# A change to a kernel

A Trainium2 kernel in Tile. Each change is traced through the code before it is run; then its result is given, and at the end why.

## The inputs

From the reference program:

~~~python
D_MODEL = 1024
BATCH = 1
SEQ = 256
DEPTH = 1
A_HEADS = 8
A_KV_HEADS = 2
A_HEAD_DIM = 64
IDX_HEADS = 8
IDX_DIM = 64
TOPK_MAX = 256
B_HEADS = 8
B_HEAD_DIM = 64
A_WIDTH = A_HEADS * A_HEAD_DIM
B_WIDTH = B_HEADS * B_HEAD_DIM
MIX_WIDTH = A_WIDTH + B_WIDTH
A_KV_WIDTH = A_KV_HEADS * A_HEAD_DIM
IDX_Q_WIDTH = IDX_HEADS * IDX_DIM
IN_SPLITS = (A_WIDTH, A_KV_WIDTH, A_KV_WIDTH, IDX_Q_WIDTH, IDX_DIM, IDX_HEADS,
             B_WIDTH, B_WIDTH, B_WIDTH, B_HEADS)
IN_COLS = sum(IN_SPLITS)
Q_BLOCK = 128
N_GROUPS = 4
EXPERTS_PER_GROUP = 8
N_EXPERTS = N_GROUPS * EXPERTS_PER_GROUP
TOPK_EXPERT = 2
D_FF_EXPERT = D_MODEL // 4
N_MOD = 6
EPS = 1e-6
HG_HEADS = 4
HG_KDIM = 128
HG_VDIM = 128
HG_WIDTH = HG_HEADS * HG_KDIM
CHUNK = 32
LRU_WIDTH = 512
LRU_BLOCKS = 8
LRU_BLOCK_DIM = LRU_WIDTH // LRU_BLOCKS
CONV_WIDTH = 4
LRU_C = 8.0
D_MIX = HG_WIDTH + LRU_WIDTH
D_IN = 4 * HG_WIDTH + 2 * LRU_WIDTH
D_FF = -(-8 * D_MODEL // (3 * 256)) * 256
def setup_inputs(seed=0):
    out = dict(first_inputs(seed))
    for name, value in second_inputs(seed + 1).items():
        if name != "x":
            out[name + "_2"] = value
    return out
def setup_inputs(seed=0):
    import zlib
    import numpy as np
    out = dict(_drawn_inputs(seed))
    spreads = {}
    factors = {'g_mix': 2.753,
     'g_out_a': 8.0,
     'g_out_b': 8.0,
     'g_ffn': 7.174,
     'b_group': 8.0,
     'b_router': 8.0,
     'g_final': 15.637,
     'mix_norm_w_2': 3.579,
     'hg_norm_w_2': 24.143,
     'lru_ba_2': 55.975,
     'lru_bx_2': 40.81,
     'ffn_norm_w_2': 13.013,
     'final_norm_w_2': 7.468,
     'conv_b_2': 5.985}
    for name, (base, spread) in spreads.items():
        noise = np.random.default_rng([zlib.crc32(name.encode()), seed]).standard_normal(out[name].shape)
        drawn = base * np.exp(spread * noise) if base else spread * noise
        out[name] = __import__('jax').numpy.asarray(drawn.astype(out[name].dtype))
    for name, factor in factors.items():
        out[name] = (out[name] * factor).astype(out[name].dtype)
    return out
~~~

## The kernel

This version passes the check below. Parts that the changes do not touch are left out, as marked.

~~~python
from contextlib import ExitStack
import concourse.bass as bass
import concourse.tile as tile
from concourse import mybir
from concourse._compat import with_exitstack
FT = mybir.dt.float32
FR = mybir.dt.float32r
BF = mybir.dt.bfloat16
I32 = mybir.dt.int32
AF = mybir.ActivationFunctionType
OP = mybir.AluOpType
AX = mybir.AxisListType
PSUM = bass.MemoryType.PSUM
T = 256
D = 1024
EPS = 1e-6
NEG = -(2.0 ** 100)
GONE = -3.0e38
# ... lines 19 to 30 stand in the diff
    pe, act, dve, pool = nc.tensor, nc.scalar, nc.vector, nc.gpsimd
    def dram(name, off, ap):
        a = A[name]
        return bass.AP(tensor=a.tensor, offset=a.offset + off, ap=ap)
    const = ctx.enter_context(tc.tile_pool(name="const", bufs=1))
    raw = ctx.enter_context(tc.tile_pool(name="raw", bufs=RAW1))
    ps = ctx.enter_context(tc.tile_pool(name="ps", bufs=8, space=PSUM))
    small = ctx.enter_context(tc.tile_pool(name="small", bufs=2))
    def bank(shape, name):
        return ps.tile(shape, FT, name=name, tag="bank")
    RAW = 2048
    trickle = []
    def load(name, shape, *src):
        n = 1
        for s in shape:
            n *= s
        t = raw.tile([128, RAW], FT, name=name, tag="raw")
        v = t[:, :n]
        if len(shape) == 2:
            v = v.rearrange("p (a b) -> p a b", a=shape[0])
        for i, s_ in enumerate(src):
            n = shape[0] // len(src)
            tc.keep_in_program_order(nc.sync.dma_start(v[:, n * i:n * i + n] if len(src) > 1 else v, s_))
        for _ in range(2):
            if trickle:
                dst, src_ = trickle.pop(0)
                tc.keep_in_program_order(nc.sync.dma_start(dst, src_))
# ... lines 58 to 62 left out
    def held(ins):
        if holding:
            tc.keep_in_program_order(ins)
# ... lines 66 to 68 left out
    def hilo(hi, lo, src, eng=dve):
        held(act.activation(hi, src, AF.Copy))
        held(eng.tensor_tensor(lo, src, f32(hi), op=OP.subtract))
    def split(src, name, n, eng=dve):
        hi = spl.tile([128, 1024], FR, name=name + "h", tag="hi")[:, :n]
        lo = spl.tile([128, 1024], FR, name=name + "l", tag="lo")[:, :n]
        hilo(hi, lo, src, eng)
        return hi, lo
    def held_pe(ins):
        if len(holding) > 1:
            tc.keep_in_program_order(ins)
    def mm(o, lhsT, rhs, start, stop):
        held_pe(pe.matmul(o, lhsT, rhs, start=start, stop=stop, skip_group_check=True))
    def warm(n):
        if n:
            p = bank([128, 128], "p_warm")
            for _ in range(n):
                tc.keep_in_program_order(
                    pe.matmul(p, ident, ones, start=True, stop=True, skip_group_check=True))
# ... lines 88 to 94 left out
    act.dma_start(bcol, dram("b_ada", 0, [[8, 128], [D, 6], [1, 8]]))
# ... lines 96 to 98 left out
    def ada_piece(v):
        w = wada.setdefault(v, [])
        q = len(w)
        w.append(load(f"wada{v}_{q}", (2, D), dram("w_ada", 2 * q * 6 * D + v * D,
                                                   [[8 * 6 * D, 128], [6 * D, 2], [1, D]])))
    WIN = 2896
    def win_load(c0, n):
        return [load_cols(f"win{c0}_{k}", "w_in", WIN, c0, n, 4 * k, 4) for k in range(2)]
    xt = const.tile([128, 2, D], FT, name="xt")
    modrow = const.tile([128, 2, D], FT, name="modrow")
# ... lines 109 to 111 left out
    raw2 = pr2.enter_context(tc.tile_pool(name="raw2", bufs=RING.count(2)))
# ... lines 113 to 115 left out
    a0 = p1.enter_context(tc.tile_pool(name="a0", bufs=1, side="right"))
# ... lines 117 to 125 left out
    for _ in range(4):
        ada_piece(0)
    tc.keep_in_program_order(nc.sync.dma_start(xt, dram("x", 0, [[D, 128], [128 * D, 2], [1, D]])))
    for _ in range(4):
        ada_piece(1)
    def small_load(dst, src):
        trickle.append((dst, src))
# ... lines 133 to 152 left out
    small_load(wst[:, 1:5], dram("w_router", 0, [[64, 128], [8 * D, 4], [1, 64]]))
# ... lines 154 to 156 left out
    for half in range(2):
        small_load(modrow[32 * half:32 * half + 1, 0, 0:512],
                          dram("b_ada", 2 * D + 512 * half, [[D, 1], [1, 512]]))
    small_load(modrow[0:1, 1], dram("b_ada", 5 * D, [[D, 1], [1, D]]))
# ... lines 161 to 169 left out
    for name in 'bq bq bk 2 2 bk bv bv 3 5 aq kv 2 2 3 3 aq 3 5 5 5 4 4 4 4'.split():
        if name == "kv":
            w_kv = load_cols("wkv", "w_in", WIN, 512, 256, 0, 8)
        elif name in COLS:
            c0, n = COLS[name]
            k = len(later[name])
            later[name].append(load_cols(f"win{c0}_{k}", "w_in", WIN, c0, n, 4 * k, 4))
        else:
            ada_piece(int(name))
    wo = []
    def wob_load():
        for i in range(2):
            wo.append(load(f"wob{i}", (2, D), dram("w_out", (512 + 256 * i) * D,
                                                  [[D, 128], [128 * D, 2], [1, D]])))
    ORDER = [[4 * q + c for c in range(4)] for q in range(NEXP // 4)]
    loads = [(e, k) for u in ORDER for k in "gud" for e in u]
    W, last = {}, []
    def load_experts(n):
        for _ in range(n):
            if not loads:
                return
            i = len(W)
# ... lines 192 to 198 stand in the diff
            if k == "d" and e in ORDER[-1]:
                last.append((v, name, e))
                if len(last) == 4:
                    for o, w in LAST:
                        for v_, n_, e_ in last:
                            tc.keep_in_program_order(
                                nc.sync.dma_start(v_[:, :, o:o + w],
                                                  dram(n_, e_ * D * 256 + o, [[2048, 128], [D, 2], [1, w]])))
            else:
                tc.keep_in_program_order(
                    nc.sync.dma_start(v, dram(name, e * D * 256, [[2048, 128], [shape[1], shape[0]], [1, shape[1]]])))
            W[e, k] = v
    def woa_load():
        for i in range(2):
            w = raw.tile([128, RAW], FT, name=f"woa{i}", tag="raw")
            v = w[:, :2048].rearrange("p (a b) -> p a b", a=2)
            for g in range(2):
                tc.keep_in_program_order(
                    nc.sync.dma_start(v[64 * g:64 * g + 64],
                                      dram("w_out", (g * 256 + 2 * i * 64) * D, [[D, 64], [64 * D, 2], [1, D]])))
            wo.append(v)
    ident = const.tile([128, 128], FT, name="ident")
    pool.memset(ident, 1.0)
    pool.affine_select(ident, ident, pattern=[[-1, 128]], base=0, channel_multiplier=1,
                       compare_op=OP.is_equal, fill=0.0)
    ident_b = const.tile([128, 128], BF, name="ident_b")
    dve.tensor_copy(ident_b, ident)
# ... lines 226 to 235 left out
    for o in range(2):
        dve.tensor_copy(dup[:, 64 * o:64 * o + 64], ident[:80, 0:64])
    maskb = a1.tile([128, 128], BF, name="maskb")
# ... lines 239 to 241 left out
    negsel = a1.tile([128, 8, 128], BF, name="negsel")
# ... lines 243 to 249 left out
    ali = a1.tile([128, 8, T], BF, name="ali")
# ... lines 251 to 254 left out
    trib = const.tile([128, 128], BF, name="trib")
# ... lines 256 to 258 left out
    oneb = const.tile([128, 128], BF, name="oneb")
# ... lines 260 to 267 left out
    cs = const.tile([128, 8], FT, name="cs")
    dve.tensor_mul(cs, sg, c8)
    csr = a1.tile([128, 8, 32], FT, name="csr")
    dve.tensor_copy(csr, cs[:, :, None].to_broadcast([128, 8, 32]))
    modcol = const.tile([128, 4, 8], FT, name="modcol")
    def ada(v):
# ... lines 274 to 286 left out
        if row:
            m = modrow[:, v // 3]
            dve.tensor_tensor(part, p, m[:, 0:512], op=OP.add)
            for half in range(2):
                p = bank([128, 512], "p_row")
                mm(p, selh[:, half, :], part, True, True)
                act.activation(m[:, 512 * half:512 * half + 512], p, AF.Copy)
        else:
            act.activation(part, p, AF.Copy)
# ... lines 296 to 301 left out
    def gate_row():
        m = modrow[:, 1]
        for q in range(4):
            for jj in range(2):
                w = wada[5][q][:, jj]
                act.activation(w, w, AF.Copy, scale=cs[:, 2 * q + jj:2 * q + jj + 1])
                pool.tensor_tensor(m, m, w, op=OP.add)
            yield
    def gate_row_end():
        m = modrow[:, 1]
        b = [bank([128, 512], "p_row") for _ in range(2)]
        for half in range(2):
            mm(b[half], ones, m[:, 512 * half:512 * half + 512], True, True)
        for half in range(2):
            act.activation(m[:, 512 * half:512 * half + 512], b[half], AF.Copy)
# ... lines 317 to 321 left out
    def rstd_of(ssq, n, name, post=None):
        t = small.tile(list(ssq.shape), FT, name=name + "s", tag="ns")
        held(act.activation(t, ssq, AF.Sqrt, bias=epsc[:, 0:1], scale=1.0 / n))
        r = post if post is not None else small.tile(list(ssq.shape), FT, name=name + "r", tag="nr")
        dve.reciprocal(r, t)
        return r
    def sumsq(src, name, junk):
        s = small.tile([128, 1], FT, name=name)
        act.activation(junk, src, AF.Square, accum_out=s)
        return s
    def transpose_block(src, banks, t):
        for j in range(8):
            pe.transpose(banks[j // 2][:, j % 2, t * 128:t * 128 + 128], src[:, j::8], ident)
    def transposes(src, by_column=False):
        out_ = [bank([128, 2, T], "p_tr") for _ in range(4)]
        if by_column:
            for j in range(8):
                for t in range(2):
                    pe.transpose(out_[j // 2][:, j % 2, t * 128:t * 128 + 128], src[:, t, j::8], ident)
        else:
            for t in range(2):
                transpose_block(src[:, t], out_, t)
        return out_
    def scaled(banks, scale, bias, hi, lo, keep):
        for j in range(8):
            p = banks[j // 2][:, j % 2]
            sc = scale[:, j:j + 1]
            if bias is None:
                act.activation(hi[:, j], p, AF.Copy, scale=sc)
                dve.scalar_tensor_tensor(lo[:, j], p, sc, f32(hi[:, j]), op0=OP.mult, op1=OP.subtract)
            else:
# ... lines 353 to 355 left out
                (dve if j % 2 else pool).tensor_tensor(lo[:, j], full, f32(hi[:, j]), op=OP.subtract)
    xn = prob1.rearrange("p (t a) b -> p t (a b)", t=2)
    g0, g1 = ada(0), ada(1)
    for _ in g0:
        pass
    for t in range(2):
        r = rstd_of(sumsq(xt[:, t], "ss", xn[:, t]), D, "rs")
        dve.tensor_scalar(xn[:, t], xt[:, t], r, None, op0=OP.mult)
    next(g1)
    xTb = [bank([128, 2, T], "p_tr") for _ in range(4)]
# ... lines 366 to 368 left out
    for _ in g1:
# ... lines 370 to 383 left out
    cumR = a1.tile([128, T], BF, name="cumR")
# ... lines 385 to 389 left out
    def proj_fm(w, dst, scale, perm=False):
        banks = []
        for jp in range(4):
            def cut(jp=jp):
                src = w[jp // 2][:, 2 * (jp % 2):2 * (jp % 2) + 2, :]
                if not perm:
                    return split(src.rearrange("p a b -> p (a b)"), "wi", 1024)
                hi = spl.tile([128, 1024], FR, name="wih", tag="hi")
                lo = spl.tile([128, 1024], FR, name="wil", tag="lo")
                for jj in range(2):
                    v = [x[:, jj * 512:jj * 512 + 512].rearrange("p (r g d) -> p r g d", r=4, g=2)
                         for x in (hi, lo)]
                    hilo(v[0], v[1], src[:, jj].rearrange("p (g r d) -> p r g d", g=2, r=4))
                return hi, lo
            def prod(hi, lo, jp=jp):
                if jp == 0:
                    banks.extend(bank([128, 2, T], "p_w") for _ in range(2))
# ... lines 407 to 412 left out
                if jp == 3:
                    for b in range(2):
                        act.activation(dst[:, 2 * b:2 * b + 2], banks[b], AF.Copy, scale=scale)
            yield cut, prod
    def proj_ik():
# ... lines 418 to 423 left out
        def prod(hi, lo):
# ... lines 425 to 427 left out
            act.activation(ikw, p, AF.Copy)
        yield cut, prod
    def proj_bv():
        pvb = []
        for jp in range(4):
# ... lines 433 to 435 left out
            def prod(hi, lo, jp=jp):
                if jp == 0:
                    pvb.extend(bank([128, 512], "p_bv") for _ in range(2))
# ... lines 439 to 444 left out
                if jp == 3:
                    for t in range(2):
                        act.activation(bv[:, t], pvb[t], AF.Copy)
            yield cut, prod
    def proj_kv():
        pk = []
        for jq in range(2):
            def cut(jq=jq):
                return split(w_kv[:, 4 * jq:4 * jq + 4, :].rearrange("p a b -> p (a b)"), "wkv", 1024)
            def prod(hi, lo, jq=jq):
# ... lines 455 to 461 left out
                if jq == 1:
                    act.activation(akv, pk[0], AF.Copy)
            yield cut, prod
    trb, add_outs = [], []
    def turn_x(t):
        b = [bank([128, 4, 128], "p_tr") for _ in range(2)]
        for j in range(8):
            held_pe(pe.transpose(b[j // 4][:, j % 4], xt[:, t, j::8], ident))
# ... lines 470 to 478 left out
    def proj_out(part_, oh, ol, rs):
        acc, kept = [], []
        for r in range(4):
            def cut(r=r):
                return split(wo[2 * part_ + r // 2][:, r % 2], "wo", 1024)
            def prod(hi, lo, r=r):
                if r == 0:
                    acc.extend([bank([128, 512], "p_wo") for _ in range(2)] for _ in range(2))
# ... lines 487 to 513 left out
    def forget():
        p = bank([128, T], "p_dup")
        mm(p, dup, ikw, True, True)
        act.activation(ikT, p, AF.Copy)
        p = bank([128, 2, 80], "p_iwt")
        for t in range(2):
            pe.transpose(p[:, t], ikw[:, t * 128:t * 128 + 128], ident[:80, :80])
# ... lines 521 to 530 left out
        dve.scalar_tensor_tensor(lf, z, 0.0, na, op0=OP.min, op1=OP.subtract)
        yield
        p = bank([8, T], "p_lft")
        for t in range(2):
            pe.transpose(p[:, t * 128:t * 128 + 128], lf[:, t], ident)
# ... lines 536 to 539 left out
        dve.tensor_tensor(rest, cum, cumR[0:8], op=OP.subtract)
        dve.tensor_copy(cumR[32:40], rest)
        dve.tensor_tensor(cumR[64:72], rest, cumR[32:40], op=OP.subtract)
        yield
        p = bank([128, 2, 8], "p_cq")
        for t in range(2):
            pe.transpose(p[:, t], cum[:, t * 128:t * 128 + 128], ident[:8, :8])
# ... lines 547 to 549 left out
    def indexer(t):
# ... lines 551 to 557 left out
        rl = prob1 if t else a0.tile([128, 8, n], FT, name="rl", tag="P0")
        banks = [bank([128, hpb, n], "p_dot") for _ in range(nb)]
# ... lines 560 to 584 left out
        sb = a1.tile([128, n], BF, name=f"selb{t}")
# ... lines 586 to 588 left out
    def attn(kind, t):
# ... lines 590 to 593 left out
        if kind == "a" and t == 0:
            p = bank([128, 2, 128], "p_av")
            for t_ in range(2):
                pe.transpose(p[:, t_], akv[:, 1, t_ * 128:t_ * 128 + 128], ident)
            dve.tensor_copy(av, p)
        banks = [bank([128, hpb, n], "p_sc") for _ in range(nb)]
        for k in range(4):
            for o in range(2):
# ... lines 602 to 604 left out
                if kind == "a":
                    mm(d, aqT[rs_, k, ts], akv[rs_, 0, 0:n], True, False)
                    mm(d, ident_b, ali[:, i, T - n:], False, False)
                    mm(d, ident_b, sel[t], False, True)
                else:
                    mm(d, bqT[rs_, k, ts], bkT[rs_, k, 0:n], True, False)
                    mm(d, negsel[:, 2 * k + o], cumR[:, 0:n], False, False)
                    mm(d[:, ts], ident_b, maskb, False, True)
        P = prob1 if t else a0.tile([128, 8, n], FT, name=kind + "P", tag="P0")
# ... lines 614 to 617 left out
        for i, b in enumerate(banks):
            s = slice(i * hpb, (i + 1) * hpb)
            dve.tensor_reduce(mx[:, s], b, axis=AX.X, op=OP.max)
            if kind == "a":
                dve.tensor_scalar(bias[:, s], mx[:, s], -1.0, None, op0=OP.mult)
            else:
                s_ = cumq[:, t].rearrange("p o k -> p (o k)")[:, s]
                dve.tensor_tensor(mx[:, s], mx[:, s], s_, op=OP.add)
                dve.tensor_tensor(bias[:, s], s_, mx[:, s], op=OP.subtract)
            for k in range(hpb):
                h = i * hpb + k
                act.activation(P[:, h], b[:, k], AF.Exp, bias=bias[:, h:h + 1], accum_out=sm[:, h:h + 1])
            if t == 0 or i % 2:
                yield
        for g in range(2):
            g4 = slice(4 * g, 4 * g + 4)
            dve.reciprocal(rc[:, g4], sm[:, g4])
            dve.tensor_tensor(P[:, g4], P[:, g4], rc[:, g4, None].to_broadcast([128, 4, n]), op=OP.mult)
            yield
        PT = a1.tile([128, t + 1, 8, 128], FT, name=kind + "PT", tag="PT", bufs=1)
        for g in range(2):
            for kb in range(t + 1):
                b = bank([128, 4, 128], "p_pt")
                for i in range(4):
                    pe.transpose(b[:, i], P[:, 4 * g + i, kb * 128:kb * 128 + 128], ident)
                if kb or g:
                    act.activation(PT[:, kb, 4 * g:4 * g + 4], b, AF.Copy)
# ... lines 645 to 679 left out
    def tick(n):
# ... lines 681 to 687 left out
        for _ in range(n):
# ... lines 689 to 706 left out
    st = proj_fm(w_iq, iqT, 1.0)
# ... lines 708 to 711 left out
    def loads1():
        wob_load()
        woa_load()
        load_experts(len(RING) - RING.count(3))
        yield
    def turn_rows():
        p_rows = bank([128, 64], "p_rows")
        pe.transpose(p_rows, rows, ident[:64, :64])
# ... lines 720 to 728 left out
    def router_weights():
# ... lines 730 to 739 left out
        mm(p, rbb, ident[:36, :36], True, True)
# ... lines 741 to 744 left out
    work = {"i": st, "k": proj_ik(), "q": proj_fm(w_bq, bqT, 0.125), "b": proj_fm(w_bk, bkT, 1.0), "v": proj_bv(),
            "a": proj_fm(w_aq, aqT, 0.125, perm=True), "n": proj_kv(), "o": proj_out(0, obT, obL, rsb),
            "F": forget(), "X": indexer(1), "Y": indexer(0), "B": attn("b", 0), "C": attn("b", 1),
            "D": attn("a", 0), "E": attn("a", 1), "2": ada(2), "3": ada(3), "4": ada(4), "5": gate_row(),
            "G": gate_out(0), "H": gate_out(1), "T": turn_rows(), "W": loads1(), "R": rstd_b(), "S": rstd_a(),
            "Z": router_weights()}
    p_ = None
    for c in "iiqikqqFqXFXbbYYbbvY5TXXF22XY25XY5v5vYXYXv2BWBa2aaBYBnGB3BC33CCCC3BCanB3C!CR4D4D4D4E4DDDEoEHoEoDEoDEEESZpppp":
        if c == "!":
            flush()
        elif c == "p":
            if p_ is None:
                p_ = proj_out(1, *oa, rsa)
            main([next(p_)], 0)
        elif c.islower():
            main([next(work[c])], 0)
        else:
            next(work[c])
    assert all(next(g, None) is None for g in work.values())
    assert next(p_, None) is None
    flush()
    oaT, oaL = oa
    rbr = const_["rbr"]
# ... lines 768 to 773 stand in the diff
    iota1 = m1.tile([128, 2 * SLOTS], FT, name="iota1")
    pool.iota(iota1, pattern=[[1, 2 * SLOTS]], base=1, channel_multiplier=0,
              allow_small_or_imprecise_dtypes=True)
    gone = m1.tile([128, 2, NEXP], FT, name="gone", tag="gone")
    selb = m1.tile([128, 2, NEXP], BF, name="selb")
    pos1 = m1.tile([128, 2, NEXP], FT, name="pos1")
    rs2 = m1.tile([128, 2], FT, name="rs2")
    ss2 = m1.tile([128, 2, 2], FT, name="ss2")
    q2 = m1.tile([128, 2], FT, name="q2")
    gmx = m1.tile([128, 2], FT, name="gmx")
# ... lines 784 to 794 stand in the diff
    def square(t, half):
        held(act.activation(xn2[:, t, halves[half]], xt[:, t, halves[half]], AF.Square,
                            accum_out=ss2[:, t, half:half + 1]))
    def rstd(t, step):
        if step == 0:
            held(dve.tensor_scalar(q2[:, t:t + 1], ss2[:, t, 0:1], 1.0 / D, EPS, op0=OP.mult, op1=OP.add))
            held(act.activation(ss2[:, t, 1:2], ss2[:, t, 1:2], AF.Sqrt, bias=q2[:, t:t + 1], scale=1.0 / D))
        else:
            held(dve.reciprocal(rs2[:, t:t + 1], ss2[:, t, 1:2]))
    def normed(t):
        held(act.activation(xn2[:, t], xt[:, t], AF.Copy, scale=rs2[:, t:t + 1]))
    def turned(t, half):
        if half:
            held(act.activation(xh[t][1], trb[t][1], AF.Copy))
        else:
            held(dve.tensor_copy(xh[t][0], trb[t][0]))
    def logits(t):
        lgb[t] = bank([128, 36], "p_lg")
        for j in range(8):
            mm(lgb[t], xh[t][j // 4][:, j % 4], wr[:, j], j == 0, j == 7)
    def groups(t):
        l_ = lg[:, t]
        m_, f_, c_, d_ = gmx[:, t:t + 1], gfi[:, t:t + 1], gsel[:, t, 0], gsel[:, t, 1]
        held(dve.scalar_tensor_tensor(l_, lgb[t], rs2[:, t:t + 1], rbr, op0=OP.mult, op1=OP.add))
        held(dve.tensor_reduce(m_, l_[:, 0:4], axis=AX.X, op=OP.max))
        held(dve.scalar_tensor_tensor(c_, l_[:, 0:4], m_, rev, op0=OP.is_equal, op1=OP.mult))
        held(dve.tensor_reduce(f_, c_, axis=AX.X, op=OP.max))
        held(dve.tensor_scalar(d_, c_, f_, -2.0e38, op0=OP.not_equal, op1=OP.mult))
    def experts(t):
        held(dve.tensor_tensor(le32[:, t].rearrange("p (g e) -> p g e", g=4),
                               lg[:, t, 4:36].rearrange("p (g e) -> p g e", g=4),
                               gsel[:, t, 1, :, None].to_broadcast([128, 4, 8]), op=OP.add))
        held(dve.max(top[:, t], le32[:, t]))
        held(dve.tensor_copy(top2[:, t, 0:2], top[:, t, 0:2]))
        held(dve.match_replace(gone[:, t], top2[:, t], le32[:, t], GONE))
        held(dve.tensor_scalar(selb[:, t], gone[:, t], GONE, None, op0=OP.is_equal))
    def rank(t):
        if t:
            mm(pos_[:, 1], oneb, selb[:, 0], False, False)
        mm(pos_[:, t], trib, selb[:, t], t == 0, True)
    def places(t):
# ... lines 836 to 848 stand in the diff
    rstd(0, 0)
    rstd(0, 1)
    add_out(1, 0)
    turned(0, 0)
    normed(0)
    turned(0, 1)
    add_out(1, 1)
    logits(0)
    trb.append(turn_x(1))
    square(1, 0)
    square(1, 1)
    rstd(1, 0)
    groups(0)
    turned(1, 0)
    turned(1, 1)
    rstd(1, 1)
    normed(1)
    warm(5)
    logits(1)
    experts(0)
    rank(0)
    warm(3)
    places(0)
    gather_t(0)
    warm(2)
    groups(1)
    experts(1)
    rank(1)
    places(1)
    warm(0)
    gather_t(1)
# ... lines 880 to 897 stand in the diff
                j = 4 * jq + jj
                if jj % 2:
                    act.activation(xg[:, j], b[:, jj], AF.Identity, bias=bf_[:, j:j + 1], scale=af[:, j:j + 1])
                else:
                    dve.tensor_scalar(xg[:, j], b[:, jj], af[:, j:j + 1], bf_[:, j:j + 1],
# ... lines 903 to 908 stand in the diff
    counts = m1.tile([128, 2, NEXP], FT, name="counts", tag="gone")[:, 0]
    dve.tensor_copy(counts, p)
    nv = m1.tile([128, 2, 2], FT, name="nv")
    dve.tensor_scalar(nv[:, 0], gmx, -1.0, None, op0=OP.mult)
    dve.tensor_scalar(nv[:, 1], top[:, :, 0], -1.0, None, op0=OP.mult)
    pg = m1.tile([128, 2], FT, name="pg")
    w1 = m1.tile([128, 2], FT, name="w1")
    comb = le32
    for t in range(2):
        act.activation(gsel[:, t, 0], lg[:, t, 0:4], AF.Exp, bias=nv[:, 0, t:t + 1], accum_out=pg[:, t:t + 1])
        act.activation(w1[:, t:t + 1], top[:, t, 1:2], AF.Exp, bias=nv[:, 1, t:t + 1])
        act.activation(comb[:, t], le32[:, t], AF.Exp, bias=nv[:, 1, t:t + 1])
    dve.tensor_scalar(w1, w1, 1.0, None, op0=OP.add)
    dve.tensor_tensor(w1, w1, pg, op=OP.mult)
# ... lines 923 to 928 stand in the diff
    dve.tensor_tensor(top1[:, nu:nu + 1], top1[:, 0:1], top1[:, nu - 1:nu], op=OP.max)
    dve.tensor_scalar(top1[:, nu:nu + 1], top1[:, nu:nu + 1], float(SLOTS), None, op0=OP.add)
    dve.tensor_reduce(top1[:, nu + 1:nu + 2], top1[:, 1:nu + 1], axis=AX.X, op=OP.max)
    cnti = m1.tile([128, nu + 2], I32, name="cnti")
    dve.tensor_copy(cnti, top1)
    class Unit:
        pass
    def gate_up(st, k):
        if k == "g":
            st.b = bank([128, 512], "p_gu")
        o = 0 if k == "g" else 256
        for j in range(8):
            for c, e in enumerate(st.es):
                s0 = SLOTS * c
                mm(st.b[SLOTS * c:SLOTS * c + SLOTS, o:o + 256], XG[st.u][:, j, s0:s0 + SLOTS], W[e, k][:, j],
                   j == 0 and o == 0, j == 7)
    def slots(st):
# ... lines 946 to 964 stand in the diff
        b = bank([128, 2, 128], "p_at")
        for f in range(2):
            pe.transpose(b[:, f, :st.n], st.s[:st.n, f::2], ident[:st.n, :st.n])
        st.aT = m1.tile([128, 2, 128], FT, name="aT", tag="aT", bufs=2)
        act.activation(st.aT[:, :, :st.n], b[:, :, :st.n], AF.Copy)
    def down(st, pieces=HALVES):
        for o, w in pieces:
            hs = slice(o, o + w)
            b = bank([128, 512], "p_dn")[:, :w]
            for f in range(2):
                for c, e in enumerate(st.es):
                    cs_ = slice(SLOTS * c, SLOTS * c + SLOTS)
                    mm(b[cs_], st.aT[:, f, cs_], W[e, "d"][:, f, hs], f == 0, f == 1)
            yf = m1.tile([128, 512], FT, name="yf", tag="yf", bufs=YF)[:st.n, :w]
            held(dve.scalar_tensor_tensor(yf, b[:st.n], st.cs[:st.n], modrow[:st.n, 1, hs], op0=OP.mult, op1=OP.mult))
            st.y[o] = yf
    def scatter(st, pieces=HALVES):
        for o, w in pieces:
            for t in range(2):
                hs = slice(o, o + w)
                b = bank([128, 512], "p_sc")[:, :w]
                mm(b, st.PT[:st.n, t], st.y[o], True, True)
                held(dve.tensor_add(xt[:, t, hs], xt[:, t, hs], b))
    def fallback():
        rv = nc.values_load(cnti[0:1, nu + 1:nu + 2])
        with tc.If(rv > 2 * SLOTS):
            over = m1.tile([128, 2, NEXP], FT, name="over", tag="gone")
            for cap, es in ((1, slice(0, 4)), (2, slice(4, NEXP - 4)), (1, slice(NEXP - 4, NEXP))):
                dve.scalar_tensor_tensor(over[:, :, es], pos1[:, :, es], float(cap * SLOTS), comb[:, :, es],
# ... lines 994 to 1004 stand in the diff
            def quarter(name, e, i, n):
                w = m1.tile([128, 512], FT, name="f_w", tag="yf", bufs=YF).rearrange("p (a b) -> p a b", b=n)
                pool.dma_start(w, dram(name, e * D * 256 + i * 512, [[2048, 128], [n, 512 // n], [1, n]]))
                return w
            for e in range(NEXP):
                b = [bank([128, 512], "f_gu") for _ in range(2)]
                for name, o in (("w_gate", 0), ("w_up", 256)):
                    for i in range(4):
                        w = quarter(name, e, i, 256)
                        for t in range(2):
                            for jj in range(2):
                                j = 2 * i + jj
                                mm(b[t][:, o:o + 256], h2f[j][:, t * 128:t * 128 + 128], w[:, jj],
                                   j == 0 and o == 0, j == 7)
                aT = []
                for t in range(2):
                    s_ = m1.tile([128, 512], FT, name="f_s", tag="yf", bufs=YF)[:, :256]
                    act.activation(s_, b[t][:, 0:256], AF.Silu)
                    dve.scalar_tensor_tensor(s_, s_, over[:, t, e:e + 1], b[t][:, 256:512],
                                             op0=OP.mult, op1=OP.mult)
                    p = bank([128, 2, 128], "f_t")
                    for f in range(2):
                        pe.transpose(p[:, f], s_[:, f::2], ident)
                    aT.append(m1.tile([128, 2, 128], FT, name="f_a", tag="aT", bufs=2))
                    act.activation(aT[t], p, AF.Copy)
                p = [[bank([128, 512], "f_d") for _ in range(2)] for _ in range(2)]
# ... lines 1031 to 1035 left out
                for t in range(2):
                    for half in range(2):
                        hs = slice(half * 512, half * 512 + 512)
                        y_ = m1.tile([128, 512], FT, name="f_y", tag="yf", bufs=YF)
                        dve.tensor_mul(y_, p[t][half], modrow[:, 1, hs])
                        dve.tensor_add(xt[:, t, hs], xt[:, t, hs], y_)
    def norm_row(i, n):
        for half in range(2):
            s = slice(half * 512, half * 512 + 512)
            tc.keep_in_program_order(
                pool.dma_start(modrow[0:1, i, s], dram(n, 512 * half, [[D, 1], [1, 512]])))
# ... lines 1047 to 1049 left out
            act.activation(modrow[:, i, s], p, AF.Copy)
            yield
    def constants2():
# ... lines 1053 to 1056 left out
        dve.tensor_tensor(le[:, 0], lb0, lm, op=OP.subtract)
        dve.tensor_tensor(le[:, 1], lb1, lm, op=OP.subtract)
# ... lines 1059 to 1087 left out
    def prepare(u):
        es = ORDER[u]
        onehot(u, pos1[:, :, es[0]:es[0] + 4], iota1[:, 0:SLOTS])
        gather(u)
    def branch(st):
        rv = nc.values_load(cnti[0:1, st.u:st.u + 1])
        with tc.If(rv > SLOTS):
            x = Unit()
            x.u, x.es, x.n, x.y = NEXP + st.u, st.es, st.n, {}
            onehot(x.u, pos1[:, :, st.es[0]:st.es[0] + 4], iota1[:, SLOTS:])
            gather(x.u)
            gate_up(x, "g")
            gate_up(x, "u")
            silu(x)
            slots(x)
            turn(x)
            down(x)
            scatter(x)
    units = []
    for u, es in enumerate(ORDER):
        st = Unit()
# ... lines 1109 to 1132 stand in the diff
                pool.dma_start(gr[8 * i:8 * i + 8], dram(n, 0, [[128, 8], [1, 128]]))
        if k == 2:
            lb, oml, sp8 = constants2()
            p = bank([128, 24], "p_gg")
            pe.transpose(p, gr, ident[:24, :24])
            gcols = const.tile([128, 24], FT, name="gcols")
            dve.tensor_copy(gcols, p)
            gg = const.tile([128, 8], FT, name="gg")
            dve.tensor_mul(gg, gcols[:, 0:8], gcols[:, 8:16])
            nr = norm_row(0, "g_final")
        if 2 <= k <= 5:
            next(nr)
    pr2.close()
    spl = ctx.enter_context(tc.tile_pool(name="spl3", bufs=3, reuse_waits="tile"))
    xp = ctx.enter_context(tc.tile_pool(name="xp", bufs=2, reuse_waits="tile"))
    s2s = small.tile([128, 2], FT, name="s2s")
    s1s = small.tile([128, 2], FT, name="s1s")
    q = const.tile([128, 2], FT, name="q")
    r12 = const.tile([128, 2], FT, name="r12")
    Xh = xp.tile([128, 8, T], FR, name="Xh", tag="X")
    Xl = xp.tile([128, 8, T], FR, name="Xl", tag="X")
    tc.keep_in_program_order(act.activation(small.tile([128, 1], FT, name="nt"), epsc[:, 0:1], AF.Sqrt))
    def features(src, js, g):
        for j0 in js[::2]:
            n = min(2, js[-1] + 1 - j0)
            p = bank([128, 2, T], "p_tr")
            for t in range(2):
                for j in range(j0, j0 + n):
                    held_pe(pe.transpose(p[:, j - j0, t * 128:t * 128 + 128], src[:, t, 128 * j:128 * j + 128], ident))
            for j in range(j0, j0 + n):
                held(act.activation(Xh[:, j], p[:, j - j0], AF.Copy, scale=g[:, j:j + 1]))
                held(dve.scalar_tensor_tensor(Xl[:, j], p[:, j - j0], g[:, j:j + 1], f32(Xh[:, j]),
                                              op0=OP.mult, op1=OP.subtract))
    def w2_load(c0):
        w = []
        for k in range(2):
            n = 2 if c0 == 512 and k == 0 else 1
            src = [dram("w_in_2", (4 * k + 4 * i // n) * 128 * 3072 + c0,
                        [[3072, 128], [128 * 3072, 4 // n], [1, 512]]) for i in range(n)]
            w.append(load(f"w2_{c0}_{k}", (4, 512), *src))
# ... lines 1173 to 1177 left out
    def fm2(w, done, on_pool=()):
        banks = []
        for jp in range(4):
            def prod(hi, lo, jp=jp):
                if jp == 0:
                    banks.extend(bank([128, 2, T], "p_w2") for _ in range(2))
# ... lines 1184 to 1192 left out
    st = fm2(w_f, lambda b: fbanks.extend(b), (0,1,))
# ... lines 1194 to 1209 left out
    b1 = p3.enter_context(tc.tile_pool(name="b1", bufs=1, reuse_waits="tile"))
    wo2 = {i: load(f"wo2_{i}", (2, D), dram("w_out_2", 256 * i * D, [[D, 128], [128 * D, 2], [1, D]]))
           for i in (2, 3, 0, 1)}
    DFF = 2816
    wffn = []
    for fg in range(11):
        src = [[2 * DFF, 128], [128 * 2 * DFF, 8], [1, 256]]
        wffn.append((load(f"wgt{fg}", (8, 256), dram("w_gate_up_2", 256 * fg, src)),
                     load(f"wup{fg}", (8, 256), dram("w_gate_up_2", DFF + 256 * fg, src)),
                     load(f"wdn{fg}", (2, D), dram("w_down_2", 256 * fg * D, [[D, 128], [128 * D, 2], [1, D]]))))
    def tm2(w, done, on_pool=()):
        banks = []
        for jp in range(4):
            def prod(hi, lo, jp=jp):
                if jp == 0:
                    banks.extend(bank([128, 512], "p_w2") for _ in range(2))
# ... lines 1226 to 1251 left out
    def decay():
# ... lines 1253 to 1273 left out
        dve.tensor_tensor(ks.rearrange("p h (c s) -> p (h c) s", s=32),
                          b3[:, :, 31:32].to_broadcast([128, 32, 32]), b3, op=OP.subtract)
# ... lines 1276 to 1288 left out
    def after_v(banks):
        for t in range(2):
            act.activation(v_[:, t], banks[t], AF.Copy, scale=r12[:, t:t + 1])
    scT = b1.tile([128, 2, 4, 128], FT, name="scT")
    kst = b1.tile([128, 2, 4, 128], FT, name="kst")
    def chunks():
# ... lines 1295 to 1298 left out
        for t in range(2):
            ts = slice(t * 128, t * 128 + 128)
            b = bank([128, 4, 128], "p_ks")
            for h in range(4):
                pe.transpose(b[:, h], ks[:, h, ts], ident)
            act.activation(kst[:, t], b, AF.Copy)
# ... lines 1305 to 1387 left out
    def hg_out():
        qd, sg2 = HG["qd"], HG["sg"]
        for t in range(2):
# ... lines 1391 to 1403 left out
            dve.tensor_reduce(s4, o_, axis=AX.X, op=OP.add)
# ... lines 1405 to 1411 left out
        for t in range(2):
            ts = slice(t * 128, t * 128 + 128)
            b = bank([128, 4, 128], "p_ot")
            for h in range(4):
                pe.transpose(b[:, h], HG["og", t][:, h], ident)
            ot = b1.tile([128, 4, 128], FT, name="ot", tag="tm", bufs=3)
            act.activation(ot, b, AF.Copy, scale=col("hg_norm_w_2"))
# ... lines 1419 to 1422 left out
    def out2():
# ... lines 1424 to 1436 left out
        for n_, c in enumerate((4, 5, 6, 7, 0, 1, 2, 3)):
            def prod(hi, lo, n_=n_, c=c):
                if n_ == 0:
                    acc.extend([bank([128, 512], "p_acc") for _ in range(2)] for _ in range(2))
# ... lines 1441 to 1452 left out
    def gate_up2(fg):
        banks = []
        n_ = 0
        for jq in range(2):
            for k in range(2):
                def prod(hi, lo, jq=jq, k=k, n_=n_):
                    if n_ == 0:
                        banks.extend(bank([128, 2, T], "p_gu") for _ in range(2))
# ... lines 1461 to 1466 left out
                    if n_ == 3:
                        for fi in range(2):
                            sl = b1.tile([128, T], FT, name="sl2", tag="sl2", bufs=2)
                            dve.tensor_tensor(sl, banks[fi][:, 0], rB5, op=OP.mult)
                            act.activation(sl, sl, AF.Silu)
                            dve.tensor_tensor(sl, sl, banks[fi][:, 1], op=OP.mult)
                            a_ = b1.tile([128, 2, T], FR, name="a_", tag="tm", bufs=3)
                            hilo(a_[:, 0], a_[:, 1], sl)
# ... lines 1475 to 1479 left out
    def down2(fg):
        for fi in range(2):
            def prod(hi, lo, fi=fi):
                f = 2 * fg + fi
                if f == 0:
                    acc2.extend([bank([128, 512], "p_acc") for _ in range(2)] for _ in range(2))
# ... lines 1486 to 1493 left out
    def over_tokens(r, rB=None):
        d = b1.tile([128, 2, 128], FT, name="diag", tag="tm", bufs=3)
        for t in range(2):
            dve.tensor_scalar(d[:, t], ident, r[:, t:t + 1], None, op0=OP.mult)
# ... lines 1498 to 1501 left out
        held(act.activation(rB, p, AF.Copy))
# ... lines 1503 to 1505 left out
    def stats():
# ... lines 1507 to 1514 left out
        act.activation(q, q, AF.Sqrt, bias=epsc[:, 1:2], scale=1.0 / D)
        act.activation(r1, s1s, AF.Sqrt, bias=epsc[:, 0:1], scale=1.0 / D)
# ... lines 1517 to 1545 left out
    work = {"f": st, "q": fm2(w_q, after_q), "x": fm2(w_x, after_x), "l": fm2(w_lg, after_lg),
            "v": tm2(w_v, after_v), "g": tm2(w_g, after_g), "w": out2(),
            "S": stats(), "D": decay(), "L": lru(), "C": chunks(), "O": lru_out(), "H": hg_out(),
# ... lines 1549 to 1555 left out
    assert all(next(g, None) is None for g in work.values())
    Xh = xp.tile([128, 8, T], FR, name="Xh", tag="X")
    Xl = xp.tile([128, 8, T], FR, name="Xl", tag="X")
# ... lines 1559 to 1561 left out
    def stats5():
        jk = b1.tile([128, 7, 512], FT, name="jk", tag="SS").rearrange("p a b -> p (a b)")
        for t in range(2):
            act.activation(jk[:, t * D:t * D + D], xt[:, t], AF.Square, accum_out=q[:, t:t + 1])
            yield
        act.activation(q, q, AF.Sqrt, bias=epsc[:, 0:1], scale=1.0 / D)
# ... lines 1568 to 1570 left out
    st = gate_up2(0)
# ... lines 1572 to 1595 left out
    tc.keep_in_program_order(act.activation(small.tile([128, 1], FT, name="nt"), epsc[:, 0:1], AF.Sqrt))
# ... lines 1597 to 1602 left out
    def rstd(t):
        held(dve.tensor_scalar(q[:, t:t + 1], ss[:, t, 0:1], 1.0 / D, EPS, op0=OP.mult, op1=OP.add))
        r = ss[:, t, 1:2]
        held(act.activation(r, r, AF.Sqrt, bias=q[:, t:t + 1], scale=1.0 / D))
# ... lines 1607 to 1609 left out
    def times_r(t, half):
        held(act.activation(og_[:, t, half], og_[:, t, half], AF.Copy, scale=ss[:, t, 1:2]))
    def store(t, half, eng):
        tc.keep_in_program_order(eng.dma_start(
            bass.AP(tensor=out.tensor, offset=out.offset + t * 128 * D + half * 512, ap=[[D, 128], [1, 512]]),
# ... lines 1615 to 1638 left out
def kernel(**inputs):
# ... lines 1640 to 1645 left out
    for name in _INS:
        a = np.ascontiguousarray(inputs[name])
        arrays[f"in_{name}_dram"] = a
        A[name] = nc.dram_tensor(f"in_{name}_dram", a.shape, mybir.dt.from_np(a.dtype),
                                 kind="ExternalInput").ap()
    out = nc.dram_tensor("out_0_dram", (1, T, D), FT, kind="ExternalOutput").ap()
# ... lines 1652 to 1655 left out
~~~

## The check

Each version is built for the chip and then run in the instruction-level simulator with its race detector on. The run must end, and the outputs must be finite and agree with the reference within bounds. A version can fail by a data race, a semaphore race, a deadlock, NaN or inf, wrong values, a read of memory that it has not written, or a refusal by the build. The simulator fills memory that was never written with NaN and refuses most reads of bytes that still belong to an earlier tile. Tile gives a tile its slot at its first write; tiles of one tag take their slots in the order in which the code first writes them, while other ready work may be reordered; a deadlock over slots is found when the kernel is built. The race detector takes semaphore waits and drains, with what follows from them, as order. Queue order serves between TensorE's matmuls and transposes, except in the row-tile case below; on another engine it does not order a compute instruction's write after an earlier compute instruction's read, whatever the distance. It also counts as data races, when nothing orders them, two engines on one PSUM bank and 32-partition quadrant, reads included; two matmuls from different row tiles of one tiling mode into one bank and quadrant; and two Pool instructions in which different Q7 cores both read or both write the same 16 partitions, the cores being counted from each operand's start partition. A wait on an engine's compute instruction covers its earlier compute instructions. Most reads of SBUF or PSUM bytes last written under another tensor's name are refused, padding included.

## Change 1, to the kernel above

~~~diff
--- before.py
+++ after.py
@@ -19,12 +19,11 @@
 SLOTS = 32
 NEXP = 32
 YF = 2
-XGB = 1
+XGB = 2
 RAW1 = 11
 HALVES = ((0, 512), (512, 512))
 LAST = ((0,512),(512,384),(896,128))
-RING = [1, 1, 2, 2, 1, 1, 1, 1, 1, 2, 1, 1, 2, 2, 1, 1, 3, 3, 3, 3, 3, 3]
-RING2 = [1, 1, 2, 2, 1, 1, 1, 1, 1, 2, 1, 1, 2, 2, 1, 1, 3, 3, 3, 3, 3, 3]
+RING = [1, 1, 2, 2, 1, 1, 1, 1, 1, 2, 1, 1, 2, 2, 1, 1, 3, 3, 3, 3, 3]
 @with_exitstack
 def tile_block(ctx: ExitStack, tc: tile.TileContext, A, out):
     nc = tc.nc
@@ -192,7 +191,7 @@
             e, k = loads.pop(0)
             name = {"g": "w_gate", "u": "w_up", "d": "w_down"}[k]
             shape = (2, D) if k == "d" else (8, 256)
-            n = RING[i] if i < len(RING) else RING2[(i - len(RING)) % len(RING2)]
+            n = RING[i % len(RING)]
             pool_, tag = (raw, "raw") if n == 1 else (raw2, "raw2") if n == 2 else (raw3, "raw3")
             t = pool_.tile([128, RAW], FT, name=f"e{k}", tag=tag)
             v = t.rearrange("p (a b) -> p a b", a=shape[0])
@@ -768,6 +767,8 @@
     p1.close()
     m1 = p2.enter_context(tc.tile_pool(name="m1", bufs=1, side="right", reuse_waits="tile"))
     raw3 = p2.enter_context(tc.tile_pool(name="raw3", bufs=RING.count(3), side="right", reuse_waits="tile"))
+    xn2 = raw3.tile([128, RAW], FT, name="xn2", tag="raw3").rearrange("p (t d) -> p t d", t=2)
+    tc.keep_in_program_order(pool.memset(xn2[:, 0, 0:1], 0.0))
     load_experts(RING.count(3))
     lg = m1.tile([128, 2, 36], FT, name="lg")
     le32 = m1.tile([128, 2, NEXP], FT, name="le32", tag="le32")
@@ -784,11 +785,11 @@
     gsel = m1.tile([128, 2, 2, 4], FT, name="gsel")
     gfi = m1.tile([128, 2], FT, name="gfi")
     top = m1.tile([128, 2, 8], FT, name="top")
-    xn2 = m1.tile([128, 2, D], FT, name="xn2", tag="xn2")
+    xn3 = m1.tile([128, 3, 2, 8, 128], BF, name="xn3")
     xh = [m1.tile([128, 8, 128], FT, name="h2", tag="xg", bufs=XGB).rearrange("p (a j) n -> p a j n", a=2),
           [m1.tile([128, 4, 128], FT, name="h2", tag="yf", bufs=YF) for _ in range(2)]]
     xh[0] = [xh[0][:, 0], xh[0][:, 1]]
-    P0 = m1.tile([128, 2, 4, SLOTS], FT, name="Pq", tag="Pq", bufs=2)
+    P0 = m1.tile([128, 2, 4, SLOTS], FT, name="P0", tag="sl")
     pos_ = bank([128, 2, NEXP], "p_pos")
     halves = [slice(0, 512), slice(512, 1024)]
     lgb = [None, None]
@@ -836,13 +837,22 @@
         held(dve.scalar_tensor_tensor(pos1[:, t], pos_[:, t], 1.0, selb[:, t], op0=OP.add, op1=OP.mult))
         held(dve.tensor_tensor(P0[:, t], iota1[:, None, 0:SLOTS].to_broadcast([128, 4, SLOTS]),
                                pos1[:, t, 0:4, None].to_broadcast([128, 4, SLOTS]), op=OP.is_equal))
-    PP, XG = {0: P0.rearrange("p t e s -> p t (e s)")}, {}
+    PP, XG = {}, {}
+    P0f = P0.rearrange("p t e s -> p t (e s)")
     xgb = [bank([128, 4, 128], "p_xg") for _ in range(2)]
     def gather_t(t):
-        gather_mm(0, xgb, t, 128)
-    def gather_mm(u, banks, t, n):
         for j in range(8):
-            mm(banks[j // 4][:, j % 4], xn2[:, t, j::8], PP[u][:, t], t == 0 and j % 4 == 0, t == 1)
+            mm(xgb[j // 4][:, j % 4], xn2[:, t, j::8], P0f[:, t], t == 0 and j % 4 == 0, t == 1)
+    def gather_mm(u, banks, t):
+        for j in range(8):
+            for i in range(3):
+                mm(banks[j // 4][:, j % 4], xn3[:, i, t, j], PP[u][:, t],
+                   t == 0 and j % 4 == 0 and i == 0, t == 1 and i == 2)
+    def cut3(src, parts):
+        act.activation(parts[0], src, AF.Copy)
+        dve.tensor_tensor(src, src, parts[0], op=OP.subtract)
+        act.activation(parts[1], src, AF.Copy)
+        dve.tensor_tensor(parts[2], src, parts[1], op=OP.subtract)
     holding += [True, True]
     square(0, 0)
     square(0, 1)
@@ -880,18 +890,18 @@
     del holding[:]
     def onehot(u, pos, slot):
         n = pos.shape[2]
-        P = m1.tile([128, 2, 4, SLOTS], FT, name="Pq", tag="Pq", bufs=2)[:, :, 0:n]
+        P = m1.tile([128, 2, 4, SLOTS], BF, name="Pq", tag="Pq", bufs=3)[:, :, 0:n]
         for t in range(2):
             dve.tensor_tensor(P[:, t], slot[:, None, :].to_broadcast([128, n, SLOTS]),
                               pos[:, t, :, None].to_broadcast([128, n, SLOTS]), op=OP.is_equal)
         PP[u] = P.rearrange("p t e s -> p t (e s)")
     def gather(u, banks=None):
-        n = PP[u].shape[2]
+        n = 4 * SLOTS
         xg = m1.tile([128, 8, 128], FT, name="xg", tag="xg", bufs=XGB)[:, :, 0:n]
         if not banks:
             banks = [bank([128, 4, 128], "p_xg")[:, :, 0:n] for _ in range(2)]
             for t in range(2):
-                gather_mm(u, banks, t, n)
+                gather_mm(u, banks, t)
         for jq in range(2):
             b = banks[jq]
             for jj in range(4):
@@ -903,6 +913,9 @@
                                       op0=OP.mult, op1=OP.add)
         XG[u] = xg
     gather(0, xgb)
+    onehot(0, pos1[:, :, 0:4], iota1[:, 0:SLOTS])
+    for t in range(2):
+        cut3(xn2[:, t].rearrange("p (n j) -> p j n", j=8), [xn3[:, i, t] for i in range(3)])
     p = bank([128, NEXP], "p_cnt")
     mm(p, oneb, selb[:, 0], True, False)
     mm(p, oneb, selb[:, 1], False, True)
@@ -923,6 +936,12 @@
     dve.reciprocal(w1, w1)
     for t in range(2):
         dve.scalar_tensor_tensor(comb[:, t], comb[:, t], w1[:, t:t + 1], selb[:, t], op0=OP.mult, op1=OP.mult)
+    comb3 = m1.tile([128, 2, NEXP, 3], BF, name="comb3")
+    crest = m1.tile([128, 2, NEXP], FT, name="crest")
+    dve.tensor_copy(comb3[:, :, :, 0], comb)
+    dve.tensor_tensor(crest, comb, comb3[:, :, :, 0], op=OP.subtract)
+    dve.tensor_copy(comb3[:, :, :, 1], crest)
+    dve.tensor_tensor(comb3[:, :, :, 2], crest, comb3[:, :, :, 1], op=OP.subtract)
     nu = len(ORDER)
     top1 = m1.tile([128, nu + 2], FT, name="top1")
     dve.tensor_reduce(top1[:, 0:nu], counts.rearrange("p (u e) -> p u e", u=nu), axis=AX.X, op=OP.max)
@@ -946,19 +965,18 @@
         P = PP[st.u]
         b = bank([128, 2, 128], "p_pw")
         for t in range(2):
-            pe.transpose(b[:st.n, t], P[:, t], ident)
+            mm(b[:st.n, t], P[:, t], ident_b, t == 0, t == 1)
         st.PT = m1.tile([128, 2, 128], FT, name="PTs", tag="PTs", bufs=2)
         act.activation(st.PT[:st.n], b[:st.n], AF.Copy)
-        b = bank([128, 1], "p_cs")
+        b = bank([128, 3], "p_cs")
         for t in range(2):
             for c, e in enumerate(st.es):
                 s0 = SLOTS * c
-                w = comb[:, t, e:e + 1]
-                mm(b[SLOTS * c:SLOTS * c + SLOTS], P[:, t, s0:s0 + SLOTS], w, t == 0, t == 1)
+                mm(b[SLOTS * c:SLOTS * c + SLOTS], P[:, t, s0:s0 + SLOTS], comb3[:, t, e], t == 0, t == 1)
         st.cs = m1.tile([128, 1], FT, name="cslot", bufs=2)
-        dve.tensor_copy(st.cs[:st.n], b[:st.n])
+        dve.tensor_reduce(st.cs[:st.n], b[:st.n], axis=AX.X, op=OP.add)
     def silu(st):
-        st.s = m1.tile([128, 256], FT, name="sl")
+        st.s = m1.tile([128, 256], FT, name="sl", tag="sl")
         act.activation(st.s[:st.n], st.b[:st.n, 0:256], AF.Silu)
         dve.tensor_tensor(st.s[:st.n], st.s[:st.n], st.b[:st.n, 256:512], op=OP.mult)
     def turn(st):
@@ -994,11 +1012,12 @@
                                          op0=OP.is_gt, op1=OP.mult)
             banks = [bank([128, 2, T], "p_tr") for _ in range(4)]
             for t in range(2):
-                transpose_block(xn2[:, t], banks, t)
-            h2f = m1.tile([128, 4, T], FT, name="f_h", tag="xg", bufs=XGB)
-            h2f = [h2f[:, j] for j in range(4)]
-            for tag in ("Pq", "PTs"):
-                h2f += [m1.tile([128, T], FT, name="f_h", tag=tag, bufs=2) for _ in range(2)]
+                for j in range(8):
+                    for i in range(3):
+                        mm(banks[j // 2][:, j % 2, t * 128:t * 128 + 128], xn3[:, i, t, j], ident_b,
+                           t == 0 and j % 2 == 0 and i == 0, t == 1 and i == 2)
+            h2f = [m1.tile([128, 4, T], FT, name="f_h", tag="xg", bufs=XGB) for _ in range(2)]
+            h2f = [h[:, j] for h in h2f for j in range(4)]
             for j in range(8):
                 dve.tensor_scalar(h2f[j], banks[j // 2][:, j % 2], af[:, j:j + 1], bf_[:, j:j + 1],
                                   op0=OP.mult, op1=OP.add)
@@ -1109,24 +1128,31 @@
         st.u, st.es, st.n, st.y = u, es, SLOTS * len(es), {}
         units.append(st)
     for k, st in enumerate(units):
+        free = 0 < k < nu - 1
+        n = len(st.es)
         gate_up(st, "g")
-        load_experts(len(st.es))
+        if not free:
+            load_experts(n)
         gate_up(st, "u")
-        load_experts(len(st.es))
+        if not free:
+            load_experts(n)
         silu(st)
         if k == 0:
             gate_row_end()
+        if k == 3:
+            fallback()
+        if k < nu - 1:
+            prepare(k + 1)
         slots(st)
         turn(st)
-        if 0 < k < nu - 1:
-            branch(st)
         if st is not units[-1]:
             down(st)
-            load_experts(len(st.es))
+            if not free:
+                load_experts(n)
             scatter(st)
-            if k == 0:
-                fallback()
-            prepare(k + 1)
+            if free:
+                branch(st)
+                load_experts(3 * n)
         if k == 0:
             gr = modrow[0:24, 0, 0:128]
             for i, n in enumerate(("g_final", "mix_norm_w_2", "ffn_norm_w_2")):
~~~

### Trace

1. The diff in order.
   - Constants: `XGB` 1 to 2; `RING` 22 to 21 entries, five 3s; `RING2` gone; load index is `i % len(RING)`.
   - `xn2` moves from `m1` to tag "raw3", first written by a Pool memset of one column.
   - `xn3` [128,3,2,8,128] BF is new; `P0` moves to tag "sl".
   - `PP` starts empty; `gather_t` uses `P0f`; `gather_mm` uses three bf16 parts; `cut3` is new.
   - `onehot` writes BF, tag "Pq", bufs 3; `gather` fixes n = 128.
   - `onehot(0)` and two `cut3` calls follow `gather(0, xgb)`.
   - `comb3` and `crest` are new.
   - `slots` uses matmuls, a [128,3] bank and a reduce.
   - `fallback` rebuilds the transposes from `xn3`; `h2f` is two "xg" tiles.
   - The unit loop: `fallback` at k = 3, `prepare` before `slots`, `branch` after `scatter`, loads moved.

2. Ring counts. 1s at 0,1,4,5,6,7,8,10,11,14,15 make 11 = `RAW1`; 2s at 2,3,9,12,13 make 5; 3s at 16 to 20 make 5. Load i therefore takes the slot of load i-21, as long as the slots of each tag come free in the order of the loads.

3. raw3 holds five slots, but `xn2` comes first. First writes are `xn2`, then loads 16, 17, 18, 19; load 20 needs a sixth. Does load 20 wait for something behind itself? It needs the release of `xn2`, whose last readers are `cut3` for t = 1: two ACT copies and two DVE subtracts. These need the norm, `gather_t(1)` and `xn3`, none of which needs load 20 or a later SP load; `wo` and the rows were issued earlier. Load 20 is a unit 1 down weight. Held ACT, DVE and PE instructions follow load 20 in the code; the printed use of `keep_in_program_order`, once per instruction on its own engine, gives an order inside an engine, and the SP queue alone stalls. No cycle is shown. Its inner workings are not printed, so some doubt stays.

4. Load timing. `loads1` issues 16, then 5, making 21. Unit 0 adds 4+4+4: loads 21-24 reuse 0-3 (gate, already read), 25-28 reuse 4-7, 29-32 reuse 8-11 after `down`. Total 33. Unit 1 adds 33-44 after `branch`, on slots of 12-23, all unit 1 weights. Unit 3 ends at 69; unit 5 at 93; unit 6 takes the last 3, giving 96. Unit 2 needs up to 35 and 45 exist; unit 6 needs up to 83 and 93 exist; unit 7 needs 95 and 96 exist. `branch` reads its weights before the loads that replace them. No `W` lookup fails.

5. The last down weights. Load 92 is created in unit 5 but not written; all four are written in unit 6 when `len(last) == 4`. Tags by index 8, 9, 10, 11: raw, raw2, raw, raw. No other raw tile is first written between 92 and its DMA, so code order holds. Slots 71 to 74 belong to units 5 and 6, already read by `gate_up`, `down` and `branch`.

6. `xn2` contents. The memset covers [:,0,0:1]; `square` and then `normed` write all 2 x 1024 columns under the same name. `gather_t(1)` reads the fp32 values before `cut3` overwrites them, and tile history orders that write after the matmuls. The Pool memset starts at partition 0, as do the Pool instructions coded around it, so no Q7 cores cross among them. Closed.

7. `cut3`. The source view "p (n j) -> p j n" is [128,8,128] and each `xn3[:, i, t]` is [128,8,128]; feature j::8 matches `xn2[:, t, j::8]`. The parts are bf16(x), bf16(x-h), and the rest rounded to bf16: about 24 bits. The DVE in-place subtract reads and writes identical elements, and `tensor_tensor` has no 2-port mode by the Trainium skill's page on VectorE. Values hold.

8. `gather_mm` flags. At t=0, j=0, i=0 start is set and clears the bank's bits; i=1,2 add on columns 0-127. j=1, i=0 has start false on clear bits, so it overwrites. j=4 starts the second bank. t=1 adds everywhere. The Trainium skill's PSUM page states exactly this add-or-overwrite rule. Both operands are bf16 with K=128, products with 0/1 exact. Does unit 0 need `PP[0]` too early? `gather(0, xgb)` skips `PP`, and `onehot(0)` fills it before `slots`.

9. `slots`. `mm(b[:st.n, t], P[:, t], ident_b, t == 0, t == 1)` gives P transposed; t=1 lands on clear bits in columns 128-255. For `p_cs`, quadrants 0, 32, 64, 96 each start at t=0 and add at t=1, with starts clearing only their own quadrant. `comb3[:, t, e]` is [128,3] at an offset of 6·(32t+e) bytes, element aligned. The reduce sums three fp32 PSUM values into fp32 [128,1]. `comb3` is written after the scale by `w1` and `selb`, before any `slots`. Legal and correct.

10. Fallback banks. [128,2,256] fp32 is 2048 B. Start occurs at t=0, j even, i=0. j odd writes columns 256-383 on clear bits; t=1 writes 128-255 and 384-511, also clear. Each then adds two parts. `h2f[j]` is [128,256], 4 per tile, and each tile is 4096 B, the size of "xg". At k=3 `XG[3]` has been read by both `gate_up` calls and `XG[4]` does not exist yet, so two slots are free. "yf", "aT" and "gone" have no live tile then; only `st.s` in "sl" lives, and fallback does not use "sl".

11. Lifetimes in `branch(k)`. "Pq": `PP[k]` is finished, `PP[k+1]` is live, x takes one; 3 suffice. "xg": `XG[k+1]` plus x is 2. "sl": `P0` ends at `gather_t(1)`, then `st.s` ends at `turn`, before x. "yf" is empty after `scatter`. "aT", "PTs" and "cslot" have 2 each. All loads coded before each If can finish before it, by step 4, and load 20 by step 3.

12. `n` in the unit loop is rebound by `for i, n in enumerate(...)` only after its last use at k=0, then set again. The overflow caps (1, 2, 1) match no branch for units 0 and 7. Fallback adding at k=3 rather than k=0 changes only the summing order of `xt`. `gate_row_end` at k=0 precedes it.

13. Space. -8192 (`xn2`) +12288 (`xn3`) +4096 (`xg`) -2048+1536 (`Pq`) +384+256 (`comb3`, `crest`) -8192 (raw3) = +128 B per partition. `P0` fits "sl" at 1024 B. The total cannot be formed; growth is small.

14. Weighing. No certain fault was met. The riskiest new access is load 20 landing in the bytes of `xn2`. It is closed by `cut3(xn2[:, t]...)` being the last reader, coded before every reader of load 20 and independent of it. Left over are a slot deadlock if kept order spans engines, and 128 B of space. A pass is forecast.

Verdict before the run: it passes the check (chance of passing: 80 in 100).

### Result

The version passed the check. It also gave the right result on a Trainium2 chip.

## Why change 1 passed

A near version deadlocked:

~~~text
DeadlockException: Deadlock detected!
Tile xn2_1840 (needed by I-1873, InstActivation from kernel.py::796) is waiting for a slot of tag 'raw3' of pool 'raw3' (bufs=5); all of that tag's slots are held by ed_1849, eu_1841, eu_1843, eu_1845, eu_1847.
Tile ed_2062 (needed by I-2063, InstDMACopy from kernel.py::208) is waiting for a slot of tag 'raw' of pool 'raw' (bufs=11); all of that tag's slots are held by ed_1045, ed_1049, ed_1051, eg_1029, eg_1031, eg_1057, eg_1059, eu_1037, eu_1039, eu_1041, eu_1043.
If the tiles on a line above must be live at the same time, raise bufs= for their tag or give some of them another tag.
  line 1677, in kernel: with tile.TileContext(nc) as tc:
~~~

From that version to this one:

~~~diff
--- before.py
+++ after.py
@@ -769,4 +769,5 @@
     raw3 = p2.enter_context(tc.tile_pool(name="raw3", bufs=RING.count(3), side="right", reuse_waits="tile"))
     xn2 = raw3.tile([128, RAW], FT, name="xn2", tag="raw3").rearrange("p (t d) -> p t d", t=2)
+    tc.keep_in_program_order(pool.memset(xn2[:, 0, 0:1], 0.0))
     load_experts(RING.count(3))
     lg = m1.tile([128, 2, 36], FT, name="lg")
@@ -890,5 +891,5 @@
     def onehot(u, pos, slot):
         n = pos.shape[2]
-        P = m1.tile([128, 2, 4, SLOTS], BF, name="Pq", tag="Pq", bufs=2)[:, :, 0:n]
+        P = m1.tile([128, 2, 4, SLOTS], BF, name="Pq", tag="Pq", bufs=3)[:, :, 0:n]
         for t in range(2):
             dve.tensor_tensor(P[:, t], slot[:, None, :].to_broadcast([128, n, SLOTS]),
@@ -1139,4 +1140,6 @@
         if k == 0:
             gate_row_end()
+        if k == 3:
+            fallback()
         if k < nu - 1:
             prepare(k + 1)
@@ -1151,6 +1154,4 @@
                 branch(st)
                 load_experts(3 * n)
-            if k == 3:
-                fallback()
         if k == 0:
             gr = modrow[0:24, 0, 0:128]
~~~

The change could most easily break at tag "raw3": `xn2` now shares five slots with the expert weights. Tile gives a slot at the first write, not at the `tile()` call.

In the near version the first write of `xn2` was the Square activation in `square`. It is coded after `load_experts(RING.count(3))` has written five tiles. The message says so: `xn2_1840` waits, and the slots are held by `ed_1849` and four `eu` tiles, which are loads 16 to 20. The weights are released only by unit 1, whose gather depends on `xn2`.

The second line fits as a consequence: `ed_2062`, likely load 21, waits for a "raw" slot. The holders are unit 0 and unit 1 weights, none read until `XG[0]` exists.

`pool.memset(xn2[:, 0, 0:1], 0.0)`, kept in program order, makes `xn2` the first "raw3" writer. Load 20 then waits instead. It needs only the end of `cut3`, which depends on no later load.

The move of `fallback()` before `prepare(k + 1)` also matters. After it, `XG[4]` would hold one of two "xg" slots while `h2f` wants two, likely another deadlock; the message does not report it (not run separately). The slot rule is the check's; the holders come from the message.

The trace in hindsight. Step 3 decided it: it put `xn2` first in "raw3", then loads 16 to 19, and showed that load 20 waits only for readers independent of it. Step 10 closed the two "xg" slots that `fallback` needs. Recounted: 11, 5 and 5 ring entries, 33 and 96 loads, and +128 bytes all hold. No step fails in its conclusion, though step 10's account of what is live at k = 3 leaves out `PP[3]` in "Pq", which `slots` reads later and whose tag `fallback` no longer uses. Step 3 rested partly on a guess about how `keep_in_program_order` acts across engines, and step 13 on a total that cannot be formed. The result settles both doubts for this build: no cycle, and the space suffices.

To carry over. When a tile moves into a tag shared with prefetched weights, list the first writes in code order against the slot count, and check that whichever write must wait is waiting on readers that do not need it.
